# A change to a kernel

A Trainium2 kernel in Tile for eight cores. Each change is traced through the code before it is run; then its result is given, and at the end why.

## The inputs

From the reference program:

~~~python
D_MODEL = 1024
BATCH = 1
SEQ = 1024
DEPTH = 1
D_MIX = 2 * D_MODEL
D_SSD = D_MIX // 2
SSD_HEAD_DIM = 64
SSD_HEADS = D_SSD // SSD_HEAD_DIM
SSD_GROUPS = 4
SSD_STATE = 128
SSD_CONV = 4
SSD_CHUNK = 128
D_POOL = D_MIX - D_SSD
POOL_WINDOWS = (2, 4, 8, 16)
POOL_GROUPS = len(POOL_WINDOWS)
POOL_GROUP_DIM = D_POOL // POOL_GROUPS
D_XBC = D_SSD + 2 * SSD_GROUPS * SSD_STATE
D_IN_PROJ = D_SSD + D_XBC + SSD_HEADS + D_POOL
D_FF = 2816
N_MOD = 9
FFN_RES = 0.5
EPS = 1e-6
kernel_name = "hybrid_ssd_pool_macaron_adaln"
~~~

## The kernel

This version passes the check below. Parts that the changes do not touch are left out, as marked.

~~~python
import numpy as np
import concourse.bass as bass
from concourse import mybir
from concourse.libnrt import PhysicalAddress, get_dma_mask_from_physical, logical_to_physical_core_id
BF = mybir.dt.bfloat16
F32 = mybir.dt.float32
ACT = mybir.ActivationFunctionType
ALU = mybir.AluOpType
AX = mybir.AxisListType
POOL = mybir.EngineType.Pool
NODE = 128
GROUP = [list(range(8))]
ALL8 = ("core_a", "core_b", "hbm")
NW = 16
HALO = 16
NT = 128 * 2 + HALO
NO = 128 + HALO
EPS = 1e-6
KORDER = (0, 2, 1, 3, 4, 6, 5, 7)
INFLIGHT = 4
TA = 64
def input_shard_spec():
    return {
        "w_ada": (None, ALL8, None),
        "c": (None, ALL8),
        "ffn1_w_gate": (None, None, "hbm"),
        "ffn1_w_up": (None, None, "hbm"),
        "ffn1_w_down": (None, "hbm", None),
        "ffn2_w_gate": (None, None, "hbm"),
        "ffn2_w_up": (None, None, "hbm"),
        "ffn2_w_down": (None, "hbm", None),
    }
def phys_of(arm, r):
    lg = arm.logical - arm.logical % 8 + r
    return logical_to_physical_core_id(lg, arm.node_id_4 & 1, trn_type="TRN2")
def pair_send(tc, cc, sem, dst_of, src_of):
    for arm in tc.SwitchCoreId([POOL], n=2 * NODE):
        me = arm.logical % 8
        pd = phys_of(arm, me ^ 1)
        pa = PhysicalAddress.from_phys(pd)
        mask = get_dma_mask_from_physical(arm.pa.phys, pd)
        cc.remote_dma(dst_of(me), src_of(me), remote_sem=sem, pid=pa.pnc, routing_id=pa.rid, dma_engine_mask=mask)
def send_to_root(tc, cc, sem, dst_of, src, acquire):
    for arm in tc.SwitchCoreId([POOL], n=2 * NODE):
        me = arm.logical % 8
        pd = phys_of(arm, 0)
        pa = PhysicalAddress.from_phys(pd)
        if me:
            cc.remote_dma(dst_of(me), src, remote_sem=sem, pid=pa.pnc, routing_id=pa.rid, dma_engine_mask=get_dma_mask_from_physical(arm.pa.phys, pd))
        else:
            n = sum(bin(get_dma_mask_from_physical(phys_of(arm, r), pd)).count("1") for r in range(1, 8))
            cc.wait_inc(sem, n, acquire=acquire)
def kernel(tc, ins, outs):
    nc = tc.nc
    PE, DVE, SC, GP, SP = nc.tensor, nc.vector, nc.scalar, nc.gpsimd, nc.sync
# ... lines 56 to 63 left out
    with ExitStack() as es:
        cpool = es.enter_context(tc.sbuf_pool(name="const", bufs=1))
        wpool = es.enter_context(tc.sbuf_pool(name="wts", bufs=NW))
        work = es.enter_context(tc.sbuf_pool(name="work", bufs=1))
        rot = es.enter_context(tc.sbuf_pool(name="rot", bufs=3))
        psum = es.enter_context(tc.psum_pool(name="psum", bufs=6))
        paux = es.enter_context(tc.psum_pool(name="paux", bufs=2))
        def mm_tile(dt=F32):
            return psum.tile([128, 512 if dt == F32 else 1024], dt, name="mm", tag="mm")
        def aux_tile(dt=F32):
            return paux.tile([128, 512 if dt == F32 else 1024], dt, name="aux", tag="aux")
        rx1 = [work.tile([128, 2, NO], BF, name=f"rx1_{i}") for i in range(4)]
        st_rx = work.tile([128, 8, 132], BF, name="st_rx")
        prev = work.tile([128, 8, 128], BF, name="prev")
        h3p = [work.tile([128, 4, 128], BF, name=f"h3p{i}") for i in range(2)]
        rx2 = [work.tile([128, 8, TA], BF, name=f"rx2_{i}") for i in range(2)]
        fin = [work.tile([128, 8, 512], BF, name=f"fin_{i}") for i in range(2)]
        modA = work.tile([128, 8, 16], F32, name="modA")
        modB = work.tile([128, 8, 24], F32, name="modB")
        modC = work.tile([128, 8, 32], F32, name="modC")
# ... lines 84 to 87 left out
        ones_bf = cpool.tile([128, 128], BF, name="ones_bf")
        GP.memset(ones_bf[:], 1.0)
        wones = cpool.tile([128, 512], BF, name="wones")
        GP.memset(wones[:], 1.0)
        ident = cpool.tile([128, 128], BF, name="ident")
        GP.affine_select(out=ident[:], in_=ones_bf[:], pattern=[[1, 128]], compare_op=ALU.is_equal, fill=0.0, base=0, channel_multiplier=-1)
        epst = cpool.tile([128, 1], F32, name="epst")
        DVE.memset(epst[:], EPS)
        onet = cpool.tile([128, 1], F32, name="onet")
        DVE.memset(onet[:], 1.0)
        wadaA = wpool.tile([128, 2048], BF, name="wadaA", tag="w")
# ... lines 99 to 101 left out
        cvec = cpool.tile([128, 1], BF, name="cvec")
        SC.dma_start(out=cvec[:], in_=ins["c"].rearrange("o p -> p o"))
        SC.preload_act_table_set("natural_log_exp_and_others")
        xA = work.tile([128, 1024], BF, name="xA", tag="F")
        xB = work.tile([128, 1024], BF, name="xB", tag="G")
        xH = work.tile([HALO, 1024], BF, name="xH")
        pbase = (pid // 2) * 256
        hbase = ((pid // 2 + 3) % 4) * 256 + 240
        SP.dma_start(out=xH[:], in_=x2d[bass.ds(hbase, HALO), :])
        SP.dma_start(out=xA[:], in_=x2d[bass.ds(pbase, 128), :])
        SP.dma_start(out=xB[:], in_=x2d[bass.ds(pbase + 128, 128), :])
        v0 = cpool.tile([72, 128], BF, name="v0")
        SC.dma_start(out=v0[:], in_=ins["b_ada"][0].rearrange("(t p) -> t p", p=128))
        v1 = cpool.tile([112, 128], BF, name="v1")
        SC.dma_start(out=v1[0:8, :], in_=ins["ffn1_norm"][0].rearrange("(t p) -> t p", p=128))
        issued = []
        def load(out, in_):
            ins_ = SP.dma_start(out=out, in_=in_).ins
            if len(issued) >= INFLIGHT:
                tc.add_manual_dep(ins_, issued[-INFLIGHT].name, mybir.DependencyInfo(mybir.DependencyClass.Sync, mybir.DependencyReason.DATA), reason="few loads under way")
            issued.append(ins_)
        def load_cols(src, c0, n):
            w = wpool.tile([128, 8, 256], BF, name="wc", tag="w")
            v = src.rearrange("(k p) f -> p k f", p=128)
            if n < 64:
                load(w[:, :, 0:n], v[:, :, c0:c0 + n])
            else:
                for h in range(2):
                    load(w[:, 4 * h:4 * h + 4, 0:n], v[:, 4 * h:4 * h + 4, c0:c0 + n])
            return w
        def load_rows(src, k0, n):
            w = wpool.tile([128, 2, 1024], BF, name="wr", tag="w")
            v = src.rearrange("(k p) f -> p k f", p=128)
            for h in range(n):
                load(w[:, h, :], v[:, k0 + h, :])
            return w
        def keep_warm(n):
            ps = aux_tile()
            for _ in range(n):
                PE.matmul(ps[:], lhsT=ones_bf[:], rhs=wones[:], start=True, stop=True)
        csil = cpool.tile([128, 1], BF, name="csil")
        ctmp = cpool.tile([128, 1], F32, name="ctmp")
        SC.activation(ctmp[:], cvec[:], ACT.Exp, scale=-1.0)
        rcol = cpool.tile([128, 4], F32, name="rcol")
        DVE.memset(rcol[:], 1.0)
        DVE.tensor_scalar_add(ctmp[:], ctmp[:], 1.0)
        DVE.reciprocal(ctmp[:], ctmp[:])
        DVE.tensor_mul(csil[:], cvec[:], ctmp[:])
        modp = cpool.tile([128, 72], F32, name="modp")
        keep_warm(7)
        psm = aux_tile()
        for t in range(16):
            PE.matmul(psm[:, t:t + 1], lhsT=wadaA[:, t * 128:(t + 1) * 128], rhs=csil[:], start=True, stop=True)
        DVE.tensor_copy(modp[:, 0:16], psm[:, 0:16])
        inc = cc.remote_dma_broadcast_einops(modA[:], modp[:, 0:16], remote_sem=sems[0], repeat="R p f -> S p R f")
        cc.wait_inc(sems[0], inc, acquire=[modA[:]])
        xsq = work.tile([128, 1024], BF, name="xsq", tag="sq")
        xsq3 = work.tile([HALO, 1024], BF, name="xsq3", tag="L")
        xsq2 = work.tile([128, 1024], BF, name="xsq2", tag="K")
        SC.activation(xsq[:], xA[:], ACT.Square, accum_out=rcol[:, 0:1])
        DVE.scalar_tensor_tensor(xsq3[:], xH[:], 1.0, xH[:], ALU.mult, ALU.mult, accum_out=rcol[0:HALO, 1:2])
        SC.activation(xsq2[:, 512:1024], xB[:, 512:1024], ACT.Square, accum_out=rcol[:, 3:4])
        DVE.scalar_tensor_tensor(xsq2[:, 0:512], xB[:, 0:512], 1.0, xB[:, 0:512], ALU.mult, ALU.mult, accum_out=rcol[:, 2:3])
        DVE.tensor_add(rcol[:, 2:3], rcol[:, 2:3], rcol[:, 3:4])
        SC.activation(rcol[:, 0:3], rcol[:, 0:3], ACT.Ln, bias=epst[:], scale=1.0 / 1024)
        SC.activation(rcol[:, 0:3], rcol[:, 0:3], ACT.Exp, scale=-0.5)
        DVE.tensor_scalar_mul(xA[:], xA[:], rcol[:, 0:1])
        SC.activation(xB[:, 512:1024], xB[:, 512:1024], ACT.Copy, scale=rcol[:, 2:3])
        DVE.tensor_scalar_mul(xH[:], xH[:], rcol[0:HALO, 1:2])
        DVE.tensor_scalar_mul(xB[:, 0:512], xB[:, 0:512], rcol[:, 2:3])
        vecs = cpool.tile([128, 208], F32, name="vecs")
        psv = aux_tile(BF)
        PE.transpose(psv[:, 0:72], v0[:], ident[0:72, 0:72])
        PE.transpose(psv[:, 72:80], v1[0:8, :], ident[0:8, 0:8])
        DVE.tensor_copy(vecs[:, 0:80], psv[:, 0:80])
        bada = vecs[:, 0:72]
        n1w, mixw, n2w, finw = (vecs[:, 72 + 8 * i:80 + 8 * i] for i in range(4))
        cw = lambda k, t: vecs[:, 104 + 16 * k + t:105 + 16 * k + t]
        cb_ = lambda t: vecs[:, 168 + t:169 + t]
        ssdw = lambda t: vecs[:, 184 + t:185 + t]
        plb = lambda t: vecs[:, 192 + t:193 + t]
        pls = lambda t: vecs[:, 200 + t:201 + t]
        mod = cpool.tile([128, 72], F32, name="mod")
        sc1 = cpool.tile([128, 8], F32, name="sc1")
        DVE.tensor_reduce(out=mod[:, 0:16], in_=modA[:].rearrange("p r f -> p f r"), axis=AX.X, op=ALU.add)
        DVE.tensor_add(mod[:, 0:16], mod[:, 0:16], bada[:, 0:16])
        DVE.scalar_tensor_tensor(sc1[:], mod[:, 8:16], 1.0, n1w, ALU.add, ALU.mult)
        h1 = work.tile([128, 8, NT], BF, name="h1", tag="C")
        keep_warm(12)
        px = [mm_tile(BF) for _ in range(4)]
        pxo = lambda d, a, b: px[d // 2][:, (d % 2) * NT + a:(d % 2) * NT + b]
        for d in range(8):
            cs = slice(d * 128, (d + 1) * 128)
            PE.transpose(pxo(d, 0, HALO), xH[:, cs], ident[0:HALO, 0:HALO])
            PE.transpose(pxo(d, HALO, HALO + 128), xA[:, cs], ident[:])
        for d in KORDER:
            PE.transpose(pxo(d, HALO + 128, NT), xB[:, d * 128:(d + 1) * 128], ident[:])
        for d in KORDER:
            if d // 2 % 2:
                DVE.tensor_scalar(h1[:, d, :], pxo(d, 0, NT), sc1[:, d:d + 1], mod[:, d:d + 1], ALU.mult, ALU.add)
            else:
                SC.activation(h1[:, d, :], pxo(d, 0, NT), ACT.Identity, bias=mod[:, d:d + 1], scale=sc1[:, d:d + 1])
        triu = cpool.tile([128, 128], BF, name="triu")
        GP.affine_select(out=triu[:], in_=ones_bf[:], pattern=[[1, 128]], compare_op=ALU.is_ge, fill=0.0, base=0, channel_multiplier=-1)
        negm = cpool.tile([128, 4, 128], BF, name="negm")
        GP.memset(negm[:], 0.0)
        GP.affine_select(out=negm[:], in_=negm[:], pattern=[[0, 4], [1, 128]], compare_op=ALU.is_ge, fill=-1e30, base=0, channel_multiplier=-1)
        om = cpool.tile([128, 128], BF, name="om")
        GP.memset(om[:], 1.0 / 1024)
        og = cpool.tile([128, 128], BF, name="og")
        GP.memset(og[:], 1.0 / 256)
        sel = cpool.tile([96, 16, 128], BF, name="sel")
        GP.memset(sel[:], 0.0)
        for b in range(3):
            GP.affine_select(out=sel[:], in_=sel[:], pattern=[[1, 16], [0, 128]], compare_op=ALU.not_equal, fill=1.0, base=32 * b, channel_multiplier=-1)
        ah = cpool.tile([128, 2, 32], BF, name="ah")
# ... lines 218 to 220 left out
        hg1 = cpool.tile([128, 8], F32, name="hg1")
        hg3 = cpool.tile([128, 8], F32, name="hg3")
        sc2 = cpool.tile([128, 8], F32, name="sc2")
        sc3 = cpool.tile([128, 8], F32, name="sc3")
        g2 = mod[:, 40:48]
        v2 = cpool.tile([24, 128], BF, name="v2")
        rows = cpool.tile([128, 3, 16], BF, name="rows")
        pc = cpool.tile([128, 513], F32, name="pc")
        dg = cpool.tile([128, 8, 128], BF, name="dg")
        an = cpool.tile([128, 16], F32, name="an")
        xT = work.tile([128, 8, NO], BF, name="xT", tag="A")
        plbs = cpool.tile([128, 8], F32, name="plbs")
        late = {}
        def load_ada(part, c0, n):
            late[part] = []
            for c in range(c0, c0 + n, 16):
                m = min(16, c0 + n - c)
                w = wpool.tile([128, 2048], BF, name="wadaB", tag="w")
                late[part].append((w, c, m))
                for b in range(0, m, 8):
                    load(w[:, b * 128:b * 128 + 1024], ins["w_ada"][0][:, (c + b) * 128:(c + b) * 128 + 1024])
        def late_loads():
            load_ada(0, 16, 24)
            late["xO"] = xO = work.tile([128, 1024], BF, name="xO", tag="F")
            late["xOH"] = xOH = work.tile([HALO, 1024], BF, name="xOH", tag="xH2")
# ... lines 246 to 282 left out
        def late_vectors():
            DVE.tensor_reduce(out=mod[:, 16:40], in_=modB[:].rearrange("p r f -> p f r"), axis=AX.X, op=ALU.add)
            DVE.tensor_add(mod[:, 16:40], mod[:, 16:40], bada[:, 16:40])
            DVE.tensor_scalar_mul(hg1[:], mod[:, 16:24], 0.5)
            DVE.scalar_tensor_tensor(sc2[:], mod[:, 32:40], 1.0, mixw, ALU.add, ALU.mult)
        def last_vectors():
            DVE.tensor_reduce(out=mod[:, 40:72], in_=modC[:].rearrange("p r f -> p f r"), axis=AX.X, op=ALU.add)
            DVE.tensor_add(mod[:, 40:72], mod[:, 40:72], bada[:, 40:72])
            DVE.tensor_scalar_mul(hg3[:], mod[:, 64:72], 0.5)
            DVE.scalar_tensor_tensor(sc3[:], mod[:, 56:64], 1.0, n2w, ALU.add, ALU.mult)
        def diagonals():
            DVE.tensor_mul(plbs[:], vecs[:, 192:200], vecs[:, 200:208])
            dcol = cpool.tile([128, 8], F32, name="dcol")
            dv = rows[:, 2, :].rearrange("p (t two) -> p t two", two=2)
            DVE.tensor_copy(dcol[0:64, :], dv[0:64, :, 0])
            DVE.tensor_copy(dcol[64:128, :], dv[64:128, :, 1])
            for t in range(8):
                DVE.tensor_scalar_mul(dg[:, t, :], ident[:], dcol[:, t:t + 1])
        def gate(act, f, cols, pg, pu):
            n = cols.stop - cols.start
            sg = rot.tile([128, NT], BF, name="sg", tag="sg")
            SC.activation(sg[:, 0:n], pg[:, cols], ACT.Silu)
            DVE.tensor_mul(act[:, f, cols], pu[:, cols], sg[:, 0:n])
        wg, wu, wd = ins["ffn1_w_gate"][0], ins["ffn1_w_up"][0], ins["ffn1_w_down"][0]
        act1 = work.tile([128, 11, NT], BF, name="act1", tag="act")
        cw_ = [(load_cols(wg, 0, 256), load_cols(wu, 0, 256))]
        first = [mm_tile() for _ in range(2)]
        for i, k in enumerate(KORDER):
            for c, p in zip(cw_[0], first):
                PE.matmul(p[:, 0:NT], lhsT=c[:, k, 0:128], rhs=h1[:, k, :], start=(i == 0), stop=(i == 7))
        first += [mm_tile() for _ in range(2)]
        for c, p in zip(cw_[0], first[2:]):
            for k in range(8):
                PE.matmul(p[:, 0:NT], lhsT=c[:, k, 128:256], rhs=h1[:, k, :], start=(k == 0), stop=(k == 7))
        for f in range(2):
            gate(act1, f, slice(0, NT), *first[2 * f:2 * f + 2])
        for f in range(2, 11):
            if f % 2 == 0:
                ncol = 256 if f < 10 else 128
                cg, cu = load_cols(wg, f * 128, ncol), load_cols(wu, f * 128, ncol)
            cols = slice((f % 2) * 128, (f % 2) * 128 + 128)
# ... lines 324 to 332 left out
        tx1 = [work.tile([128, 2, NO], BF, name=f"tx1_{i}") for i in range(4)]
        def down1(i, off, tail=None):
            po = mm_tile()
            for j in range(2):
                d = 2 * i + j
                for k in range(11):
                    PE.matmul(po[:, j * NO:(j + 1) * NO], lhsT=wr[k // 2][:, k % 2, d * 128:(d + 1) * 128], rhs=act1[:, k, bass.ds(off, NO)], start=(k == 0), stop=(k == 10 and tail is None))
                if tail:
                    tail(po[:, j * NO:(j + 1) * NO], j)
            return po
# ... lines 343 to 352 left out
        xo = work.tile([128, 8, NO], F32, name="xo", tag="B")
        sq2 = work.tile([128, 8, NO], BF, name="sq2", tag="sq")
        pss = aux_tile()
        for i in range(4):
            cc.wait_inc(sems[2 + i], 16, acquire=[rx1[i][:]])
        for i in range(4):
            po = down1(i, par * 128, tail=lambda o, j: PE.matmul(o, lhsT=ident[:], rhs=rx1[i][:, j, :], start=False, stop=True))
            for j in range(2):
                d = 2 * i + j
                DVE.scalar_tensor_tensor(xo[:, d, :], po[:, j * NO:(j + 1) * NO], hg1[:, d:d + 1], xT[:, d, :], ALU.mult, ALU.add)
                SC.activation(sq2[:, d, :], xo[:, d, :], ACT.Square)
            for d in (range(2 * i - 2, 2 * i) if i < 3 else range(4, 8)):
                if d >= 0:
                    PE.matmul(pss[:, 0:NO], lhsT=om[:], rhs=sq2[:, d, :], start=(d == 0), stop=(d == 7))
        late_products(1)
        keep_warm(5)
        def rstd(rst, ps):
            SC.activation(rst, ps, ACT.Ln, bias=epst[:])
            SC.activation(rst, rst, ACT.Exp, scale=-0.5)
        def norm_apply(x, n, rst, sc, sh, out_of):
            for d in range(8):
                if d % 2 == 0:
                    t = rot.tile([128, NO], F32, name="xn", tag="xn")
                    DVE.scalar_tensor_tensor(t[:, 0:n], x[:, d, :], sc[:, d:d + 1], rst, ALU.mult, ALU.mult)
                    SC.activation(out_of(d), t[:, 0:n], ACT.Identity, bias=sh[:, d:d + 1])
                else:
                    t = rot.tile([128, NO], F32, name="xp", tag="xp")
# ... lines 380 to 384 left out
        rst2 = work.tile([128, NO], F32, name="rst2", tag="rst")
        rstd(rst2[:], pss[:, 0:NO])
        h2 = work.tile([128, 8, NO], BF, name="h2", tag="H")
# ... lines 388 to 398 left out
        dtv = cpool.tile([128, 16], F32, name="dtv")
        t16 = cpool.tile([128, 16], F32, name="t16")
        dt = cpool.tile([128, 16], F32, name="dt")
        adt = cpool.tile([128, 16], F32, name="adt")
        rr = cpool.tile([96, 128], BF, name="rr")
        nrr = cpool.tile([96, 128], BF, name="nrr")
        rd = cpool.tile([96, 128], F32, name="rd")
        rm = cpool.tile([96, 128], BF, name="rm")
        acs = cpool.tile([128, 32], F32, name="acs")
        dsv = cpool.tile([128, 16], F32, name="dsv")
        zs = work.tile([128, 8, 128], BF, name="zs", tag="G")
        st = work.tile([128, 8, 132], BF, name="st", tag="F")
        def decay_1():
            SC.activation(an[:], rows[:, 1, :], ACT.Exp)
            DVE.tensor_add(dtv[:], pdt[:, 0:16], rows[:, 0, :])
            DVE.scalar_tensor_tensor(t16[:], dtv[:], -1.0, dtv[:], ALU.mult, ALU.min)
            SC.activation(t16[:], t16[:], ACT.Exp)
            SC.activation(t16[:], t16[:], ACT.Ln, bias=onet[:])
        def decay_2():
            DVE.scalar_tensor_tensor(dt[:], dtv[:], 0.0, t16[:], ALU.max, ALU.add)
            DVE.scalar_tensor_tensor(adt[:], dt[:], -1.0, an[:], ALU.mult, ALU.mult)
            DVE.tensor_copy(ah[:, 0, 0:16], adt[:])
            DVE.tensor_sub(ah[:, 1, 0:16], adt[:], ah[:, 0, 0:16])
        def decay_3():
            prw = aux_tile()
            for b in range(3):
                for j in range(2):
                    PE.matmul(prw[32 * b:32 * b + 32, 0:128], lhsT=ah[:, j, :], rhs=triu[:], start=(j == 0), stop=(j == 1))
            DVE.tensor_copy(rr[:], prw[0:96, 0:128])
            DVE.tensor_sub(rd[:], prw[0:96, 0:128], rr[:])
            DVE.tensor_copy(rr[32:64, :], rd[32:64, :])
            DVE.tensor_copy(rm[64:96, :], rd[64:96, :])
            DVE.tensor_sub(rr[64:96, :], rd[64:96, :], rm[64:96, :])
            DVE.tensor_scalar_mul(nrr[:], rr[:], -1.0)
        def decay_4():
            pcs = aux_tile()
            PE.matmul(pcs[:, 0:16], lhsT=rr[:], rhs=sel[:, :, 0], start=True, stop=True)
            PE.matmul(pcs[:, 16:32], lhsT=rr[:, 127:128].broadcast_to([96, 128]), rhs=sel[:, :, 0], start=True, stop=True)
            DVE.tensor_copy(acs[:], pcs[:, 0:32])
            DVE.tensor_sub(dsv[:], acs[:, 16:32], acs[:, 0:16])
            SC.activation(dsv[:], dsv[:], ACT.Exp)
            DVE.tensor_mul(dsv[:], dsv[:], dt[:])
            ae = acs[:, 16:32].rearrange("p (a b) -> p a b", b=2)
            GP.tensor_copy(st[:, :, 128:130], ae)
            GP.tensor_sub(st[:, :, 130:132], ae, st[:, :, 128:130])
        xbc = work.tile([128, 16, 128], BF, name="xbc", tag="C")
        cvs = {}
        def project(t):
            if t % 2 == 0:
                cvs["w"] = load_cols(w_in, 1024 + t * 128, 256)
            ps = mm_tile()
            for k in range(8):
                PE.matmul(ps[:, 0:131], lhsT=cvs["w"][:, k, (t % 2) * 128:(t % 2) * 128 + 128], rhs=h2[:, k, 13:NO], start=(k == 0), stop=(k == 7))
            cvs[t] = ps
        def conv(*ts):
            os = []
            for t in ts:
                if t % 4 == 0:
                    cvs["cv"] = rot.tile([128, 4, 128], F32, name="cv", tag="cv")
                os.append(cvs["cv"][:, t % 4, :])
                SC.activation(os[-1], cvs[t][:, 0:128], ACT.Identity, bias=cb_(t), scale=cw(0, t))
            for k in range(1, 4):
                for t, o in zip(ts, os):
                    DVE.scalar_tensor_tensor(o, cvs[t][:, k:128 + k], cw(k, t), o, ALU.mult, ALU.add)
        def silu(t):
            SC.activation(xbc[:, t:t + 4, :], cvs["cv"][:], ACT.Silu)
        btok = work.tile([128, 4, 128], BF, name="btok", tag="I")
        xdt = work.tile([128, 16, 64], BF, name="xdt", tag="K")
        xds = work.tile([128, 16, 64], BF, name="xds", tag="L")
        ptk = {}
        def token_major(half):
            px = mm_tile(BF)
            for t in range(4):
                PE.transpose(px[:, t * 128:(t + 1) * 128], xbc[:, 4 * half + t, :], ident[:])
            hs = slice(8 * half, 8 * half + 8)
            ptk[half] = px[:, 0:512].rearrange("p (h c) -> p h c", c=64)
            DVE.tensor_mul(xds[:, hs, :], ptk[half], dsv[:, hs].unsqueeze(2).broadcast_to([128, 8, 64]))
        def x_dt(half):
            hs = slice(8 * half, 8 * half + 8)
            DVE.tensor_mul(xdt[:, hs, :], ptk[half], dt[:, hs].unsqueeze(2).broadcast_to([128, 8, 64]))
        def states(half):
            pst = mm_tile()
            for g in (2 * half, 2 * half + 1):
                o = pst[:, (g % 2) * 256:(g % 2) * 256 + 256]
                PE.matmul(o, lhsT=btok[:, g, :], rhs=xds[:, 4 * g:4 * g + 4, :], start=True, stop=True)
            SC.copy(st[:, 4 * half:4 * half + 4, 0:128], pst[:].rearrange("p (a b) -> p a b", b=128))
        u = work.tile([128, 8, NO], F32, name="u", tag="A")
        df = work.tile([128, 8, 128], BF, name="df", tag="M2")
        uw = {}
        def project_u(t):
            if t % 2 == 0:
                uw["w"] = load_cols(w_in, 3088 + t * 128, 256)
            ps = mm_tile()
            a = HALO + 1 - (2, 4, 8, 16)[t // 2]
            for k in range(8):
                PE.matmul(ps[:, a:NO], lhsT=uw["w"][:, k, (t % 2) * 128:(t % 2) * 128 + 128], rhs=h2[:, k, a:NO], start=(k == 0), stop=(k == 7))
            SC.copy(u[:, t, a:NO], ps[:, a:NO])
        def windows(g, eng):
            ug = u[:, 2 * g:2 * g + 2, :]
            cur, lo = ug, HALO + 1 - (2, 4, 8, 16)[g]
            for s in range(g + 1):
                step = 1 << s
                nlo = lo + step if s < g else HALO
                nxt = rot.tile([128, 2, NO], F32, name="pw", tag="pw")
                eng.tensor_add(nxt[:, :, nlo:NO], cur[:, :, nlo:NO], cur[:, :, nlo - step:NO - step])
                cur, lo = nxt, nlo
            pm = rot.tile([128, 2, 128], F32, name="pm", tag="pm")
            eng.tensor_mul(pm[:], cur[:, :, HALO:NO], pc[:, g * 128:(g + 1) * 128].unsqueeze(1).broadcast_to([128, 2, 128]))
            eng.tensor_sub(df[:, 2 * g:2 * g + 2, :], pm[:], ug[:, :, HALO:NO])
        def project_z(t):
            if t % 2 == 0:
                uw["z"] = load_cols(w_in, t * 128, 256)
            for k in range(8):
                PE.matmul(pz2[:, (t % 4) * 128:(t % 4) * 128 + 128], lhsT=uw["z"][:, k, (t % 2) * 128:(t % 2) * 128 + 128], rhs=h2[:, k, HALO:NO], start=(k == 0), stop=(k == 7))
        decay_1()
        project(8)
        project(9)
        pz2 = mm_tile()
        project_z(4)
        project_z(5)
        decay_2()
        decay_3()
        conv(8, 9)
        project_z(6)
        project_z(7)
        decay_4()
        project(10)
        project(11)
        conv(10, 11)
        for i, p in enumerate((pz, pz2)):
            SC.activation(zs[:, 4 * i:4 * i + 4, :], p[:].rearrange("p (a b) -> p a b", b=128), ACT.Silu)
        silu(8)
        project(12)
        project_u(6)
        project(13)
        conv(12, 13)
        project_u(7)
        windows(3, GP)
        project(14)
        project_u(4)
        project(15)
        conv(14, 15)
        silu(12)
        project_u(5)
        windows(2, GP)
        pb = mm_tile(BF)
        for g in range(4):
            PE.transpose(pb[:, g * 128:(g + 1) * 128], xbc[:, 8 + g, :], ident[:])
        SC.copy(btok[:], pb[:, 0:512])
        for t in (0, 2):
            project(t)
            project(t + 1)
            conv(t, t + 1)
        silu(0)
        project(4)
        project(5)
        conv(4, 5)
        token_major(0)
        project(6)
        project(7)
        conv(6, 7)
        silu(4)
        SC.preload_act_table_set("natural_log_exp_and_others")
        states(0)
        x_dt(0)
        project_u(2)
        token_major(1)
        project_u(3)
        states(1)
        inc = cc.remote_dma_broadcast_einops(st_rx[:], st[:], remote_sem=sems[6], rearrange="R p S f -> S p R f")
        cc.wait_inc(sems[6], inc, acquire=[st_rx[:]])
        x_dt(1)
        last_vectors()
        diagonals()
        project_u(0)
        project_u(1)
        dl = cpool.tile([128, 8, 2], F32, name="dl")
        hf = work.tile([128, 8, 128], F32, name="hf", tag="E")
        hb = work.tile([128, 8, 128], BF, name="hb", tag="J")
        DVE.memset(hf[:, 0, :], 0.0)
        DVE.tensor_add(dl[:], st_rx[:, :, 128:130], st_rx[:, :, 130:132])
        SC.activation(dl[:], dl[:], ACT.Exp)
        DVE.tensor_copy(hf[:, 1, :], st_rx[:, 0, 0:128])
        for c in range(1, 7):
            for hh in range(2):
                cs = slice(hh * 64, hh * 64 + 64)
                DVE.scalar_tensor_tensor(hf[:, c + 1, cs], hf[:, c, cs], dl[:, c, hh:hh + 1], st_rx[:, c, cs], ALU.mult, ALU.add)
            if c % 2 == 0:
                a = 0 if c == 2 else c
                SC.copy(hb[:, a:c + 2, :], hf[:, a:c + 2, :])
        inc = cc.remote_dma_broadcast_einops(prev[:], hb[:], remote_sem=sems[7], rearrange="R p S f -> S p R f")
        windows(1, GP)
        windows(0, GP)
        cc.wait_inc(sems[7], inc, acquire=[prev[:]])
        ed = work.tile([128, 16, 128], BF, name="ed", tag="act")
        scb = work.tile([128, 16, 128], BF, name="scb")
        sdb = work.tile([128, 16, 128], BF, name="sdb", tag="D")
        csd = work.tile([128, 16, 128], BF, name="csd", tag="M")
        cbb = work.tile([128, 4, 128], BF, name="cbb")
        pcb = aux_tile()
        for g in range(4):
            PE.matmul(pcb[:, g * 128:(g + 1) * 128], lhsT=xbc[:, 8 + g, :], rhs=xbc[:, 12 + g, :], start=True, stop=True)
        DVE.tensor_copy(cbb[:], pcb[:].rearrange("p (a b) -> p a b", b=128))
        for g in range(4):
            gs = slice(4 * g, 4 * g + 4)
            ps = mm_tile()
            PE.matmul(ps[:], lhsT=ident[:], rhs=negm[:].rearrange("p a b -> p (a b)"), start=True, stop=False)
            PE.matmul(ps[:], lhsT=nrr[:], rhs=sel[:, gs, :].rearrange("p a b -> p (a b)"), start=False, stop=False)
            for j in range(4):
                PE.matmul(ps[:, j * 128:(j + 1) * 128], lhsT=sel[:, 4 * g + j, :], rhs=rr[:], start=False, stop=(j == 3))
            SC.activation(ed[:, gs, :], ps[:].rearrange("p (a b) -> p a b", b=128), ACT.Exp)
            DVE.tensor_mul(scb[:, gs, :], ed[:, gs, :], cbb[:, g, :].unsqueeze(1).broadcast_to([128, 4, 128]))
        for g in range(4):
            gs = slice(4 * g, 4 * g + 4)
            ps = mm_tile()
            for j in range(4):
                PE.matmul(ps[:, j * 128:(j + 1) * 128], lhsT=sel[:, 4 * g + j, :], rhs=rr[:], start=True, stop=True)
            SC.activation(sdb[:, gs, :], ps[:].rearrange("p (a b) -> p a b", b=128), ACT.Exp)
            DVE.tensor_mul(csd[:, gs, :], sdb[:, gs, :], xbc[:, 12 + g, :].unsqueeze(1).broadcast_to([128, 4, 128]))
        pw = wpool.tile([128, 8, 256], BF, name="pwt", tag="w")
        SP.dma_start(out=pw[:], in_=ins["pool_w"][0].rearrange("g (k p) d -> p (g k) d", p=128))
        wo_p = [load_rows(ins["w_out"][0], 8 + k, 2) for k in range(0, 8, 2)]
        wo_s = [load_rows(ins["w_out"][0], k, 2) for k in range(0, 8, 2)]
        yg = work.tile([128, 8, 128], F32, name="yg", tag="B2")
        ysq = work.tile([128, 8, 128], BF, name="ysq", tag="F")
        rn = work.tile([128, 4, 128], F32, name="rn")
        ys = work.tile([128, 8, 128], BF, name="ys", tag="J")
        pys = []
        for half in range(2):
            ps = mm_tile()
            pys.append(ps)
            for t in range(4):
                tt = 4 * half + t
                PE.matmul(ps[:, t * 128:(t + 1) * 128], lhsT=dg[:, tt, :], rhs=xbc[:, tt, :], start=(t == 0), stop=False)
            for t in range(4):
                for j in range(2):
                    h = 8 * half + 2 * t + j
                    PE.matmul(ps[j * 64:(j + 1) * 64, t * 128:(t + 1) * 128], lhsT=xdt[:, h, :], rhs=scb[:, h, :], start=False, stop=False)
        yp = work.tile([128, 8, 128], BF, name="yp", tag="N")
        for g in (0, 1, 3, 2):
            ps = mm_tile()
            for dd in range(2):
                for k in range(2):
                    PE.matmul(ps[:, dd * 128:(dd + 1) * 128], lhsT=pw[:, 2 * g + k, dd * 128:(dd + 1) * 128], rhs=df[:, 2 * g + k, :], start=(k == 0), stop=(k == 1))
            for dd in range(2):
                t = 2 * g + dd
                if g % 2:
                    SC.activation(yp[:, t, :], ps[:, dd * 128:(dd + 1) * 128], ACT.Identity, bias=plbs[:, t:t + 1], scale=pls(t))
                else:
                    DVE.tensor_scalar(yp[:, t, :], ps[:, dd * 128:(dd + 1) * 128], plb(t), pls(t), ALU.add, ALU.mult)
# ... lines 649 to 661 left out
        def group_norm(half):
            for g in (2 * half, 2 * half + 1):
                for k in range(2):
                    PE.matmul(pn[:, g * 128:(g + 1) * 128], lhsT=og[:], rhs=ysq[:, 2 * g + k, :], start=(k == 0), stop=(k == 1))
            hs = slice(2 * half, 2 * half + 2)
            rstd(rn[:, hs, :], pn[:, half * 256:half * 256 + 256].rearrange("p (a b) -> p a b", b=128))
            for t in range(4 * half, 4 * half + 4):
                DVE.scalar_tensor_tensor(ys[:, t, :], yg[:, t, :], ssdw(t), rn[:, t // 2, :], ALU.mult, ALU.mult)
        x2 = work.tile([128, 8, 128], F32, name="x2")
        sq3 = work.tile([128, 8, 128], BF, name="sq3", tag="sq")
# ... lines 672 to 690 left out
        rst3 = work.tile([128, 128], F32, name="rst3", tag="rst")
        rstd(rst3[:], pss3[:, 0:128])
        h3o = [work.tile([128, 4, 128], BF, name=f"h3o{i}") for i in range(2)]
# ... lines 694 to 699 left out
        act2 = work.tile([128, 11, 256], BF, name="act2", tag="act")
# ... lines 701 to 703 left out
        first = [(mm_tile(), mm_tile()) for _ in range(3)]
# ... lines 705 to 725 left out
        xf = work.tile([128, 8, 128], F32, name="xf", tag="B")
        xm = work.tile([128, 8, TA], F32, name="xm", tag="B2")
        tx2 = [work.tile([128, 8, TA], BF, name=f"tx2_{i}") for i in range(2)]
        sqf = work.tile([128, 8, 128], BF, name="sqf", tag="sq")
        xw = work.tile([128, 8, 128], BF, name="xw", tag="H")
        rf = cpool.tile([128, 1], F32, name="rf")
        of = [work.tile([128, 512], BF, name=f"of{i}") for i in range(2)]
        def down2(ds, base, piece, own):
            po = mm_tile()
            for j, d in enumerate(ds):
                o = po[:, j * TA:(j + 1) * TA]
                for k in range(11):
                    PE.matmul(o, lhsT=wr[k // 2][:, k % 2, d * 128:(d + 1) * 128], rhs=act2[:, k, base:base + TA], start=(j == 0 and k == 0), stop=(not own and j == len(ds) - 1 and k == 10))
            if own:
                PE.matmul(po[:, 0:len(ds) * TA], lhsT=ident[:], rhs=rx2[piece][:, ds[0]:ds[-1] + 1, :].rearrange("p a b -> p (a b)"), start=False, stop=True)
            return po
        def to_partner(piece):
            po = down2(range(8), 128 + piece * TA, piece, False)
            SC.copy(tx2[piece][:], po[:].rearrange("p (a b) -> p a b", b=TA))
            pair_send(tc, cc, sems[10 + piece], lambda me: rx2[piece][:], lambda me: tx2[piece][:])
            cc.wait_inc(sems[10 + piece], 16, acquire=[rx2[piece][:]])
        def own_residual(piece):
            ts = slice(piece * TA, piece * TA + TA)
            for h0, n in ((0, 4), (4, 2), (6, 2)):
                hs = slice(h0, h0 + n)
                po = down2(range(h0, h0 + n), piece * TA, piece, True)
                DVE.tensor_mul(xm[:, hs, :], po[:, 0:n * TA].rearrange("p (a b) -> p a b", b=TA), hg3[:, hs].unsqueeze(2).broadcast_to([128, n, TA]))
                DVE.tensor_add(xf[:, hs, ts], xm[:, hs, :], x2[:, hs, ts])
                SC.activation(sqf[:, hs, ts], xf[:, hs, ts], ACT.Square)
                DVE.tensor_mul(xw[:, hs, ts], xf[:, hs, ts], finw[:, hs].unsqueeze(2).broadcast_to([128, n, TA]))
# ... lines 756 to 778 left out
~~~

## The check

Each version is built for the chip and then run in the instruction-level simulator with its race detector on. The run must end, and the outputs must be finite and agree with the reference within bounds. A version can fail by a data race, a semaphore race, a deadlock, NaN or inf, wrong values, a read of memory that it has not written, or a refusal by the build. The simulator fills memory that was never written with NaN and refuses most reads of bytes that still belong to an earlier tile. Tile gives a tile its slot at its first write; tiles of one tag take their slots in the order in which the code first writes them, while other ready work may be reordered; a deadlock over slots is found when the kernel is built.

## Change 1, to the kernel above

~~~diff
--- before.py
+++ after.py
@@ -16,7 +16,6 @@
 NT = 128 * 2 + HALO
 NO = 128 + HALO
 EPS = 1e-6
-KORDER = (0, 2, 1, 3, 4, 6, 5, 7)
 INFLIGHT = 4
 TA = 64
 def input_shard_spec():
@@ -66,6 +65,7 @@
         wpool = es.enter_context(tc.sbuf_pool(name="wts", bufs=NW))
         work = es.enter_context(tc.sbuf_pool(name="work", bufs=1))
         rot = es.enter_context(tc.sbuf_pool(name="rot", bufs=3))
+        rot6 = es.enter_context(tc.sbuf_pool(name="rot6", bufs=6))
         psum = es.enter_context(tc.psum_pool(name="psum", bufs=6))
         paux = es.enter_context(tc.psum_pool(name="paux", bufs=2))
         def mm_tile(dt=F32):
@@ -115,10 +115,15 @@
         v1 = cpool.tile([112, 128], BF, name="v1")
         SC.dma_start(out=v1[0:8, :], in_=ins["ffn1_norm"][0].rearrange("(t p) -> t p", p=128))
         issued = []
+        def after(ins_, other, why):
+            tc.add_manual_dep(ins_, other.name, mybir.DependencyInfo(mybir.DependencyClass.Sync, mybir.DependencyReason.DATA), reason=why)
+        hold = []
         def load(out, in_):
             ins_ = SP.dma_start(out=out, in_=in_).ins
+            if len(issued) == 2 and hold:
+                after(ins_, hold[0], "the gather goes first")
             if len(issued) >= INFLIGHT:
-                tc.add_manual_dep(ins_, issued[-INFLIGHT].name, mybir.DependencyInfo(mybir.DependencyClass.Sync, mybir.DependencyReason.DATA), reason="few loads under way")
+                after(ins_, issued[-INFLIGHT], "few loads under way")
             issued.append(ins_)
         def load_cols(src, c0, n):
             w = wpool.tile([128, 8, 256], BF, name="wc", tag="w")
@@ -152,23 +157,25 @@
         psm = aux_tile()
         for t in range(16):
             PE.matmul(psm[:, t:t + 1], lhsT=wadaA[:, t * 128:(t + 1) * 128], rhs=csil[:], start=True, stop=True)
-        DVE.tensor_copy(modp[:, 0:16], psm[:, 0:16])
+        xsq3 = work.tile([HALO, 1024], BF, name="xsq3", tag="L")
+        DVE.scalar_tensor_tensor(xsq3[:], xH[:], 1.0, xH[:], ALU.mult, ALU.mult, accum_out=rcol[0:HALO, 1:2])
+        hold.append(DVE.tensor_copy(modp[:, 0:16], psm[:, 0:16]).ins)
         inc = cc.remote_dma_broadcast_einops(modA[:], modp[:, 0:16], remote_sem=sems[0], repeat="R p f -> S p R f")
         cc.wait_inc(sems[0], inc, acquire=[modA[:]])
         xsq = work.tile([128, 1024], BF, name="xsq", tag="sq")
-        xsq3 = work.tile([HALO, 1024], BF, name="xsq3", tag="L")
         xsq2 = work.tile([128, 1024], BF, name="xsq2", tag="K")
         SC.activation(xsq[:], xA[:], ACT.Square, accum_out=rcol[:, 0:1])
-        DVE.scalar_tensor_tensor(xsq3[:], xH[:], 1.0, xH[:], ALU.mult, ALU.mult, accum_out=rcol[0:HALO, 1:2])
+        SC.activation(rcol[:, 0:2], rcol[:, 0:2], ACT.Ln, bias=epst[:], scale=1.0 / 1024)
+        SC.activation(rcol[:, 0:2], rcol[:, 0:2], ACT.Exp, scale=-0.5)
         SC.activation(xsq2[:, 512:1024], xB[:, 512:1024], ACT.Square, accum_out=rcol[:, 3:4])
         DVE.scalar_tensor_tensor(xsq2[:, 0:512], xB[:, 0:512], 1.0, xB[:, 0:512], ALU.mult, ALU.mult, accum_out=rcol[:, 2:3])
+        DVE.tensor_scalar_mul(xA[:], xA[:], rcol[:, 0:1])
         DVE.tensor_add(rcol[:, 2:3], rcol[:, 2:3], rcol[:, 3:4])
-        SC.activation(rcol[:, 0:3], rcol[:, 0:3], ACT.Ln, bias=epst[:], scale=1.0 / 1024)
-        SC.activation(rcol[:, 0:3], rcol[:, 0:3], ACT.Exp, scale=-0.5)
-        DVE.tensor_scalar_mul(xA[:], xA[:], rcol[:, 0:1])
+        DVE.tensor_scalar_mul(xH[:], xH[:], rcol[0:HALO, 1:2])
+        SC.activation(rcol[:, 2:3], rcol[:, 2:3], ACT.Ln, bias=epst[:], scale=1.0 / 1024)
+        SC.activation(rcol[:, 2:3], rcol[:, 2:3], ACT.Exp, scale=-0.5)
+        DVE.tensor_scalar_mul(xB[:, 0:512], xB[:, 0:512], rcol[:, 2:3])
         SC.activation(xB[:, 512:1024], xB[:, 512:1024], ACT.Copy, scale=rcol[:, 2:3])
-        DVE.tensor_scalar_mul(xH[:], xH[:], rcol[0:HALO, 1:2])
-        DVE.tensor_scalar_mul(xB[:, 0:512], xB[:, 0:512], rcol[:, 2:3])
         vecs = cpool.tile([128, 208], F32, name="vecs")
         psv = aux_tile(BF)
         PE.transpose(psv[:, 0:72], v0[:], ident[0:72, 0:72])
@@ -190,17 +197,17 @@
         keep_warm(12)
         px = [mm_tile(BF) for _ in range(4)]
         pxo = lambda d, a, b: px[d // 2][:, (d % 2) * NT + a:(d % 2) * NT + b]
-        for d in range(8):
-            cs = slice(d * 128, (d + 1) * 128)
-            PE.transpose(pxo(d, 0, HALO), xH[:, cs], ident[0:HALO, 0:HALO])
-            PE.transpose(pxo(d, HALO, HALO + 128), xA[:, cs], ident[:])
-        for d in KORDER:
-            PE.transpose(pxo(d, HALO + 128, NT), xB[:, d * 128:(d + 1) * 128], ident[:])
-        for d in KORDER:
-            if d // 2 % 2:
-                DVE.tensor_scalar(h1[:, d, :], pxo(d, 0, NT), sc1[:, d:d + 1], mod[:, d:d + 1], ALU.mult, ALU.add)
-            else:
-                SC.activation(h1[:, d, :], pxo(d, 0, NT), ACT.Identity, bias=mod[:, d:d + 1], scale=sc1[:, d:d + 1])
+        def x_transposed(*ds):
+            for d in ds:
+                cs = slice(d * 128, (d + 1) * 128)
+                PE.transpose(pxo(d, 0, HALO), xH[:, cs], ident[0:HALO, 0:HALO])
+                PE.transpose(pxo(d, HALO, HALO + 128), xA[:, cs], ident[:])
+                PE.transpose(pxo(d, HALO + 128, NT), xB[:, cs], ident[:])
+            for d in ds:
+                if d // 2 % 2:
+                    DVE.tensor_scalar(h1[:, d, :], pxo(d, 0, NT), sc1[:, d:d + 1], mod[:, d:d + 1], ALU.mult, ALU.add)
+                else:
+                    SC.activation(h1[:, d, :], pxo(d, 0, NT), ACT.Identity, bias=mod[:, d:d + 1], scale=sc1[:, d:d + 1])
         triu = cpool.tile([128, 128], BF, name="triu")
         GP.affine_select(out=triu[:], in_=ones_bf[:], pattern=[[1, 128]], compare_op=ALU.is_ge, fill=0.0, base=0, channel_multiplier=-1)
         negm = cpool.tile([128, 4, 128], BF, name="negm")
@@ -227,6 +234,8 @@
         rows = cpool.tile([128, 3, 16], BF, name="rows")
         pc = cpool.tile([128, 513], F32, name="pc")
         dg = cpool.tile([128, 8, 128], BF, name="dg")
+        dgc = work.tile([128, 6, 4, 128], BF, name="dgc", tag="M")
+        PECONV = (9, 11, 1, 3, 5, 7)
         an = cpool.tile([128, 16], F32, name="an")
         xT = work.tile([128, 8, NO], BF, name="xT", tag="A")
         plbs = cpool.tile([128, 8], F32, name="plbs")
@@ -290,6 +299,10 @@
             DVE.tensor_add(mod[:, 40:72], mod[:, 40:72], bada[:, 40:72])
             DVE.tensor_scalar_mul(hg3[:], mod[:, 64:72], 0.5)
             DVE.scalar_tensor_tensor(sc3[:], mod[:, 56:64], 1.0, n2w, ALU.add, ALU.mult)
+        def conv_diagonals(i):
+            for t in PECONV[2 * i:2 * i + 2]:
+                for k in range(4):
+                    DVE.tensor_scalar_mul(dgc[:, PECONV.index(t), k, :], ident[:], cw(k, t))
         def diagonals():
             DVE.tensor_mul(plbs[:], vecs[:, 192:200], vecs[:, 200:208])
             dcol = cpool.tile([128, 8], F32, name="dcol")
@@ -307,9 +320,16 @@
         act1 = work.tile([128, 11, NT], BF, name="act1", tag="act")
         cw_ = [(load_cols(wg, 0, 256), load_cols(wu, 0, 256))]
         first = [mm_tile() for _ in range(2)]
-        for i, k in enumerate(KORDER):
-            for c, p in zip(cw_[0], first):
-                PE.matmul(p[:, 0:NT], lhsT=c[:, k, 0:128], rhs=h1[:, k, :], start=(i == 0), stop=(i == 7))
+        def first_products(*ks):
+            for k in ks:
+                for c, p in zip(cw_[0], first):
+                    PE.matmul(p[:, 0:NT], lhsT=c[:, k, 0:128], rhs=h1[:, k, :], start=(k == 0), stop=(k == 7))
+        x_transposed(0, 1)
+        x_transposed(2, 3)
+        x_transposed(4, 5)
+        first_products(0, 2, 1)
+        x_transposed(6, 7)
+        first_products(3, 4, 6, 5, 7)
         first += [mm_tile() for _ in range(2)]
         for c, p in zip(cw_[0], first[2:]):
             for k in range(8):
@@ -361,6 +381,8 @@
                 d = 2 * i + j
                 DVE.scalar_tensor_tensor(xo[:, d, :], po[:, j * NO:(j + 1) * NO], hg1[:, d:d + 1], xT[:, d, :], ALU.mult, ALU.add)
                 SC.activation(sq2[:, d, :], xo[:, d, :], ACT.Square)
+            if i < 3:
+                conv_diagonals(i)
             for d in (range(2 * i - 2, 2 * i) if i < 3 else range(4, 8)):
                 if d >= 0:
                     PE.matmul(pss[:, 0:NO], lhsT=om[:], rhs=sq2[:, d, :], start=(d == 0), stop=(d == 7))
@@ -450,18 +472,30 @@
             for k in range(8):
                 PE.matmul(ps[:, 0:131], lhsT=cvs["w"][:, k, (t % 2) * 128:(t % 2) * 128 + 128], rhs=h2[:, k, 13:NO], start=(k == 0), stop=(k == 7))
             cvs[t] = ps
+        def taps(*ts):
+            for t in ts:
+                if t in PECONV:
+                    cvs[t, 0] = rot6.tile([128, 131], BF, name="cp", tag="cp")
+                    SC.copy(cvs[t, 0][:], cvs[t][:, 0:131])
+                else:
+                    cvs[t, 0] = rot6.tile([128, 128], F32, name="cv", tag="cv")
+                    SC.activation(cvs[t, 0][:], cvs[t][:, 0:128], ACT.Identity, bias=cb_(t), scale=cw(0, t))
         def conv(*ts):
-            os = []
+            for k in range(1, 4):
+                for t in ts:
+                    o = cvs[t, 0][:]
+                    DVE.scalar_tensor_tensor(o, cvs[t][:, k:128 + k], cw(k, t), o, ALU.mult, ALU.add)
+        def pe_conv(t):
+            ps = mm_tile()
+            for k in range(4):
+                PE.matmul(ps[:, 0:128], lhsT=dgc[:, PECONV.index(t), k, :], rhs=cvs[t, 0][:, k:128 + k], start=(k == 0), stop=(k == 3))
+            cvs[t, 1] = ps
+        def silu(*ts):
             for t in ts:
-                if t % 4 == 0:
-                    cvs["cv"] = rot.tile([128, 4, 128], F32, name="cv", tag="cv")
-                os.append(cvs["cv"][:, t % 4, :])
-                SC.activation(os[-1], cvs[t][:, 0:128], ACT.Identity, bias=cb_(t), scale=cw(0, t))
-            for k in range(1, 4):
-                for t, o in zip(ts, os):
-                    DVE.scalar_tensor_tensor(o, cvs[t][:, k:128 + k], cw(k, t), o, ALU.mult, ALU.add)
-        def silu(t):
-            SC.activation(xbc[:, t:t + 4, :], cvs["cv"][:], ACT.Silu)
+                if t in PECONV:
+                    SC.activation(xbc[:, t, :], cvs[t, 1][:, 0:128], ACT.Silu, bias=cb_(t))
+                else:
+                    SC.activation(xbc[:, t, :], cvs[t, 0][:], ACT.Silu)
         btok = work.tile([128, 4, 128], BF, name="btok", tag="I")
         xdt = work.tile([128, 16, 64], BF, name="xdt", tag="K")
         xds = work.tile([128, 16, 64], BF, name="xds", tag="L")
@@ -513,65 +547,105 @@
         decay_1()
         project(8)
         project(9)
+        taps(8, 9)
         pz2 = mm_tile()
         project_z(4)
-        project_z(5)
         decay_2()
         decay_3()
-        conv(8, 9)
+        conv(8)
+        project_z(5)
+        project(10)
+        project(11)
+        taps(10, 11)
+        decay_4()
+        conv(10)
         project_z(6)
         project_z(7)
-        decay_4()
-        project(10)
-        project(11)
-        conv(10, 11)
+        pe_conv(9)
+        pe_conv(11)
         for i, p in enumerate((pz, pz2)):
             SC.activation(zs[:, 4 * i:4 * i + 4, :], p[:].rearrange("p (a b) -> p a b", b=128), ACT.Silu)
-        silu(8)
-        project(12)
+        silu(8, 9, 10, 11)
+        project(0)
+        project(1)
+        taps(0, 1)
+        conv(0)
         project_u(6)
-        project(13)
-        conv(12, 13)
-        project_u(7)
-        windows(3, GP)
-        project(14)
-        project_u(4)
-        project(15)
-        conv(14, 15)
-        silu(12)
-        project_u(5)
-        windows(2, GP)
+        project(2)
+        pe_conv(1)
+        project(3)
+        taps(2, 3)
+        conv(2)
+        silu(0, 1)
         pb = mm_tile(BF)
         for g in range(4):
             PE.transpose(pb[:, g * 128:(g + 1) * 128], xbc[:, 8 + g, :], ident[:])
         SC.copy(btok[:], pb[:, 0:512])
-        for t in (0, 2):
-            project(t)
-            project(t + 1)
-            conv(t, t + 1)
-        silu(0)
+        project_u(7)
+        windows(3, GP)
         project(4)
+        pe_conv(3)
         project(5)
-        conv(4, 5)
-        token_major(0)
+        taps(4, 5)
+        conv(4)
+        silu(2, 3)
+        pe_conv(5)
+        silu(4, 5)
         project(6)
         project(7)
-        conv(6, 7)
-        silu(4)
-        SC.preload_act_table_set("natural_log_exp_and_others")
+        taps(6, 7)
+        token_major(0)
+        conv(6)
+        pe_conv(7)
+        silu(6, 7)
+        project_u(4)
         states(0)
-        x_dt(0)
-        project_u(2)
+        project_u(5)
         token_major(1)
-        project_u(3)
+        project(12)
+        project(13)
         states(1)
         inc = cc.remote_dma_broadcast_einops(st_rx[:], st[:], remote_sem=sems[6], rearrange="R p S f -> S p R f")
         cc.wait_inc(sems[6], inc, acquire=[st_rx[:]])
+        taps(12, 13)
+        conv(12, 13)
+        project(14)
+        project(15)
+        taps(14, 15)
+        conv(14, 15)
+        silu(12, 13, 14, 15)
+        SC.preload_act_table_set("natural_log_exp_and_others")
+        x_dt(0)
         x_dt(1)
+        for t in (2, 3, 0, 1):
+            project_u(t)
         last_vectors()
         diagonals()
-        project_u(0)
-        project_u(1)
+        ed = work.tile([128, 16, 128], BF, name="ed", tag="act")
+        scb = work.tile([128, 16, 128], BF, name="scb")
+        sdb = work.tile([128, 16, 128], BF, name="sdb", tag="D")
+        csd = work.tile([128, 16, 128], BF, name="csd", tag="M")
+        cbb = work.tile([128, 4, 128], BF, name="cbb")
+        pcb = aux_tile()
+        for g in range(4):
+            PE.matmul(pcb[:, g * 128:(g + 1) * 128], lhsT=xbc[:, 8 + g, :], rhs=xbc[:, 12 + g, :], start=True, stop=True)
+        SC.copy(cbb[:], pcb[:].rearrange("p (a b) -> p a b", b=128))
+        def scores(g):
+            gs = slice(4 * g, 4 * g + 4)
+            ps = mm_tile()
+            PE.matmul(ps[:], lhsT=ident[:], rhs=negm[:].rearrange("p a b -> p (a b)"), start=True, stop=False)
+            PE.matmul(ps[:], lhsT=nrr[:], rhs=sel[:, gs, :].rearrange("p a b -> p (a b)"), start=False, stop=False)
+            for j in range(4):
+                PE.matmul(ps[:, j * 128:(j + 1) * 128], lhsT=sel[:, 4 * g + j, :], rhs=rr[:], start=False, stop=(j == 3))
+            SC.activation(ed[:, gs, :], ps[:].rearrange("p (a b) -> p a b", b=128), ACT.Exp)
+            DVE.tensor_mul(scb[:, gs, :], ed[:, gs, :], cbb[:, g, :].unsqueeze(1).broadcast_to([128, 4, 128]))
+        def decayed_c(g):
+            gs = slice(4 * g, 4 * g + 4)
+            ps = mm_tile()
+            for j in range(4):
+                PE.matmul(ps[:, j * 128:(j + 1) * 128], lhsT=sel[:, 4 * g + j, :], rhs=rr[:], start=True, stop=True)
+            SC.activation(sdb[:, gs, :], ps[:].rearrange("p (a b) -> p a b", b=128), ACT.Exp)
+            DVE.tensor_mul(csd[:, gs, :], sdb[:, gs, :], xbc[:, 12 + g, :].unsqueeze(1).broadcast_to([128, 4, 128]))
         dl = cpool.tile([128, 8, 2], F32, name="dl")
         hf = work.tile([128, 8, 128], F32, name="hf", tag="E")
         hb = work.tile([128, 8, 128], BF, name="hb", tag="J")
@@ -587,34 +661,14 @@
                 a = 0 if c == 2 else c
                 SC.copy(hb[:, a:c + 2, :], hf[:, a:c + 2, :])
         inc = cc.remote_dma_broadcast_einops(prev[:], hb[:], remote_sem=sems[7], rearrange="R p S f -> S p R f")
-        windows(1, GP)
-        windows(0, GP)
+        windows(2, GP)
         cc.wait_inc(sems[7], inc, acquire=[prev[:]])
-        ed = work.tile([128, 16, 128], BF, name="ed", tag="act")
-        scb = work.tile([128, 16, 128], BF, name="scb")
-        sdb = work.tile([128, 16, 128], BF, name="sdb", tag="D")
-        csd = work.tile([128, 16, 128], BF, name="csd", tag="M")
-        cbb = work.tile([128, 4, 128], BF, name="cbb")
-        pcb = aux_tile()
         for g in range(4):
-            PE.matmul(pcb[:, g * 128:(g + 1) * 128], lhsT=xbc[:, 8 + g, :], rhs=xbc[:, 12 + g, :], start=True, stop=True)
-        DVE.tensor_copy(cbb[:], pcb[:].rearrange("p (a b) -> p a b", b=128))
+            scores(g)
         for g in range(4):
-            gs = slice(4 * g, 4 * g + 4)
-            ps = mm_tile()
-            PE.matmul(ps[:], lhsT=ident[:], rhs=negm[:].rearrange("p a b -> p (a b)"), start=True, stop=False)
-            PE.matmul(ps[:], lhsT=nrr[:], rhs=sel[:, gs, :].rearrange("p a b -> p (a b)"), start=False, stop=False)
-            for j in range(4):
-                PE.matmul(ps[:, j * 128:(j + 1) * 128], lhsT=sel[:, 4 * g + j, :], rhs=rr[:], start=False, stop=(j == 3))
-            SC.activation(ed[:, gs, :], ps[:].rearrange("p (a b) -> p a b", b=128), ACT.Exp)
-            DVE.tensor_mul(scb[:, gs, :], ed[:, gs, :], cbb[:, g, :].unsqueeze(1).broadcast_to([128, 4, 128]))
-        for g in range(4):
-            gs = slice(4 * g, 4 * g + 4)
-            ps = mm_tile()
-            for j in range(4):
-                PE.matmul(ps[:, j * 128:(j + 1) * 128], lhsT=sel[:, 4 * g + j, :], rhs=rr[:], start=True, stop=True)
-            SC.activation(sdb[:, gs, :], ps[:].rearrange("p (a b) -> p a b", b=128), ACT.Exp)
-            DVE.tensor_mul(csd[:, gs, :], sdb[:, gs, :], xbc[:, 12 + g, :].unsqueeze(1).broadcast_to([128, 4, 128]))
+            decayed_c(g)
+        windows(1, DVE)
+        windows(0, DVE)
         pw = wpool.tile([128, 8, 256], BF, name="pwt", tag="w")
         SP.dma_start(out=pw[:], in_=ins["pool_w"][0].rearrange("g (k p) d -> p (g k) d", p=128))
         wo_p = [load_rows(ins["w_out"][0], 8 + k, 2) for k in range(0, 8, 2)]
@@ -635,7 +689,7 @@
                     h = 8 * half + 2 * t + j
                     PE.matmul(ps[j * 64:(j + 1) * 64, t * 128:(t + 1) * 128], lhsT=xdt[:, h, :], rhs=scb[:, h, :], start=False, stop=False)
         yp = work.tile([128, 8, 128], BF, name="yp", tag="N")
-        for g in (0, 1, 3, 2):
+        for g in (3, 1, 0, 2):
             ps = mm_tile()
             for dd in range(2):
                 for k in range(2):
~~~

### Trace

1. Hunks in order.
- `KORDER` is deleted.
- Pool `rot6`, `bufs=6`, is added. It later holds tags `cp` ([128,131] bf16) and `cv` ([128,128] fp32).
- `after` and `hold` are added: load number 2 gets a dependency on `hold[0]`.
- The `xsq3` square moves before the `modp` copy, and `rcol` normalisation splits into columns 0:2 and 2:3.
- The `px` transposes become `x_transposed(*ds)`, interleaved with `first_products` (tag `mm`, 6 slots).
- `dgc` [128,6,4,128] bf16 is added on tag `M`, with `PECONV` and `conv_diagonals`, called for i=0,1,2.
- `conv` splits into `taps`, `conv`, `pe_conv`, `silu`.
- The project/u/z schedule is reordered; tiles 12..15 now come after the state broadcast on `sems[6]`.
- `ed`, `scb`, `sdb`, `csd`, `cbb`, `pcb` are declared earlier, and the scores become functions.
- `windows(2, GP)` moves between send and wait of `sems[7]`; `windows(1)` and `windows(0)` move to DVE.
- The pool-output order becomes (3,1,0,2).

2. `KORDER`: all three printed uses are rewritten. Left-out lines are marked as untouched by the change; no printed line names it afterwards.

3. `hold`: could load 2 wait on something behind it on SP? The first printed calls of `load` are in `cw_`, after `hold.append(...)`. `load_cols(wg, 0, 256)` makes loads 0 and 1; load 2 is the first half of `wu`. It waits for the DVE copy of `psm`, which needs `wadaA`, `csil` and, by DVE order, `xH`. `xH` is issued on SP earlier, and `wadaA` is declared earlier (its load is left out). None of these needs load 2 or later. No cycle. Later loads wait on `issued[-4]`, always earlier.

4. `rcol`: column 0 comes from the Square on `xA`, column 1 rows 0:16 from `xsq3`, other rows from the memset 1.0. `Ln` then `Exp` on 0:2 follow both. Column 2 gets the half sum, then `tensor_add` with column 3, then `Ln` and `Exp`, then both `xB` scalings. Every multiply reads a finished column. The `xA` scaling follows the Square that reads raw `xA`; each half of `xB` is squared before it is scaled. `xsq3` on tag `L` is still written before `xds`.

5. `x_transposed`: for d=0,1 the six transposes go to `px[0]`, columns 0:272 and 272:544 of a 1024-column bf16 bank, then ScalarE evacuates both. For 2,3 `px[1]` goes to VectorE, for 4,5 `px[2]` to ScalarE, for 6,7 `px[3]` to VectorE. Each call writes its bank fully before its readers. Transposes do not accumulate, so clearing of bits is harmless.
Slots in first-write order: px0, px1, px2, first0, first1, px3: six of six. The next pair needs px0 and px1, whose readers are already behind.

6. `first_products(0, 2, 1)` then `(3, 4, 6, 5, 7)`: is any k lost, or `start` not first? The order is 0,2,1,3,4,6,5,7: eight distinct values. `start=(k == 0)` falls on the first and `stop=(k == 7)` on the last. `h1` at 0,1,2 is written by the first two `x_transposed` calls, and 3,4,5 by earlier calls too. The two sums own separate banks, which the Trainium skill on PSUM requires for two open groups with a start flag each on the same quadrants.

7. Does moving the `xA`, `xB` readers later cross a reuse of tags `F`, `G`? `xO` on `F` is written in `late_loads`, whose call is not printed. Its loads come after the first weights by its role, but the call line is left out. `zs` (`G`) and `st` (`F`) are far later. Nothing printed conflicts.

8. `conv_diagonals`: who writes `cw`, i.e. `vecs[:, 104:168]`? Printed writes cover 0:80; the rest lies in left-out `late_transposes`. `v1` has 112 rows, giving columns 72:184, so `mixw` (80:88) and all of `cw` are rows of the same tile. `late_vectors` needs `mixw` and makes `hg1`, which the same `down1` loop reads before `conv_diagonals(0)`. This strongly suggests, without showing it, that `cw` is ready. i=0 builds (9,11), i=1 (1,3), i=2 (5,7): six indices, 24 diagonals, all of `dgc`. Operands are SBUF bf16 with an fp32 [128,1] scalar, legal on VectorE.

9. Tag `M`: `dgc` is first written in the `down1` loop and last read in `pe_conv(7)`. `csd` is first written in `decayed_c(0)`, later in code. Declaring `csd` earlier takes no slot. No wait runs backwards. `ed` (`act`) and `sdb` (`D`) likewise keep their first writes.

10. `pe_conv` arithmetic: `project` fills `ps[:, 0:131]`; `taps` copies exactly 131 columns to `cp`. k=0 reads 0:128, k=3 reads 3:131, all written. The diagonal times the shifted row gives cw(k)·x[k:k+128], and `silu` adds `bias=cb_(t)`. That equals the old sum with input and weight rounded to bf16, accumulated in fp32 PSUM. The odd bf16 start is element-aligned, as the SBUF page of the Trainium skill demands. `start` and `stop` are at k=0 and k=3.

11. `rot6` slots: `cp` serves 9,11,1,3,5,7, six tiles for six slots. `cv` serves 8,10,0,2,4,6, then 12,13,14,15 reuse slots of 8,10,0,2, all read by earlier `silu` calls. Keys `cvs[t]`, `cvs[t,0]`, `cvs[t,1]` and `cvs["w"]` do not clash. Each even `project` is followed by its odd partner before another even one: (8,9), (10,11), (0,1), (2,3), (4,5), (6,7), (12,13), (14,15). The u and z pairs hold too.

12. `mm` occupancy, first trips: pz, 8, 9, pz2, 10, 11 is six. `pe_conv(9)` needs a seventh: tile 9 was freed by `taps(8, 9)`, and 8 by `conv(8)`, both before. `pe_conv(11)` finds 8 or 11 freed. `pz` and `pz2` end at the `zs` activations. Is any tile held by a reader after the requester?
Middle: at `pe_conv(1)`, 0 is freed by `conv(0)`, 1 by `taps`, u6 by its copy; 2 and the new tile remain. `project(3)` fits.
End: `ptk[0]` and `ptk[1]` live until `x_dt`, with 12, 13 and `pst`: five. `conv(12, 13)` precedes `project(14)`, so the count then is four before `x_dt`. The four `project_u` tiles are freed one by one.

13. State path: `token_major(0)` needs xbc 0..3, written by `silu(0, 1)` and `silu(2, 3)`; `token_major(1)` needs 4..7, from `silu(4, 5)` and `silu(6, 7)`. `btok` needs 8..11, before `pb`. `dsv` and the extra `st` columns come from `decay_4`, before. Thus the broadcast sends a complete `st`. xbc 12..15 are finished before `pcb` and `decayed_c`. Waits on `sems[6]` and `sems[7]` still have one send each, and no count changes.

14. Windows: u 4,5 precede `windows(2, GP)`; u 0..3 precede `windows(1, DVE)` and `windows(0, DVE)`. All `df` groups precede the yp loop, so (3,1,0,2) only permutes. Operands are SBUF from partition 0, legal on both engines and free of the two-quadrant VectorE condition. The `pw` slots, three, turn over in code order: each step reads only the previous tile.

15. Space: tag `M` grows by at most 2048 bytes from `csd`'s 4096. `rot6` adds 6×512 + 6×262 = 4644. Removing `rot` `cv` frees 3×2048 = 6144. The net is about 0.5 KiB before padding; the total cannot be formed from the printed lines.

16. Weighing: no fault is found. The riskiest new access is `conv_diagonals` reading `cw` early; its writer is left out, but `hg1` and `mixw` from the same `v1` are consumed in that loop. For the reused `M` slot, code order from `pe_conv(7)` to `decayed_c(0)` closes it. Remaining doubts are the unseen `late_*` calls and the exact space. The forecast is a pass.

Verdict before the run: it passes the check (chance of passing: 82 in 100).

### Result

The version passed the check.

## Why change 1 passed

A near version deadlocked:

~~~text
concourse.bass_interp.DeadlockException: Deadlock detected!
Tile cv_2524 (needed by I-2525, InstActivation from kernel.py::481) is waiting for a slot of tag 'cv' (without tag= or offset=, a tile's tag is its name) of pool 'rot' (bufs=3); all of that tag's slots are held by cv_2491, cv_2493, cv_2522.
Tile mm_2565 (needed by I-2566, InstMatmult from kernel.py::527) is waiting for a slot of tag 'mm' (without tag= or offset=, a tile's tag is its name) of pool 'psum' (bufs=6); all of that tag's slots are held by mm_2408, mm_2458, mm_2504, mm_2513, mm_2542, mm_2552.
[cut]
~~~

From that version to this one:

~~~diff
--- before.py
+++ after.py
@@ -66,4 +66,5 @@
         work = es.enter_context(tc.sbuf_pool(name="work", bufs=1))
         rot = es.enter_context(tc.sbuf_pool(name="rot", bufs=3))
+        rot6 = es.enter_context(tc.sbuf_pool(name="rot6", bufs=6))
         psum = es.enter_context(tc.psum_pool(name="psum", bufs=6))
         paux = es.enter_context(tc.psum_pool(name="paux", bufs=2))
@@ -234,5 +235,5 @@
         pc = cpool.tile([128, 513], F32, name="pc")
         dg = cpool.tile([128, 8, 128], BF, name="dg")
-        dgc = work.tile([128, 6, 4, 128], BF, name="dgc", tag="D2")
+        dgc = work.tile([128, 6, 4, 128], BF, name="dgc", tag="M")
         PECONV = (9, 11, 1, 3, 5, 7)
         an = cpool.tile([128, 16], F32, name="an")
@@ -475,8 +476,8 @@
             for t in ts:
                 if t in PECONV:
-                    cvs[t, 0] = rot.tile([128, 131], BF, name="cp", tag="cp")
+                    cvs[t, 0] = rot6.tile([128, 131], BF, name="cp", tag="cp")
                     SC.copy(cvs[t, 0][:], cvs[t][:, 0:131])
                 else:
-                    cvs[t, 0] = rot.tile([128, 128], F32, name="cv", tag="cv")
+                    cvs[t, 0] = rot6.tile([128, 128], F32, name="cv", tag="cv")
                     SC.activation(cvs[t, 0][:], cvs[t][:, 0:128], ACT.Identity, bias=cb_(t), scale=cw(0, t))
         def conv(*ts):
@@ -563,4 +564,6 @@
         pe_conv(9)
         pe_conv(11)
+        for i, p in enumerate((pz, pz2)):
+            SC.activation(zs[:, 4 * i:4 * i + 4, :], p[:].rearrange("p (a b) -> p a b", b=128), ACT.Silu)
         silu(8, 9, 10, 11)
         project(0)
@@ -569,6 +572,4 @@
         conv(0)
         project_u(6)
-        for i, p in enumerate((pz, pz2)):
-            SC.activation(zs[:, 4 * i:4 * i + 4, :], p[:].rearrange("p (a b) -> p a b", b=128), ACT.Silu)
         project(2)
         pe_conv(1)
@@ -589,4 +590,6 @@
         conv(4)
         silu(2, 3)
+        pe_conv(5)
+        silu(4, 5)
         project(6)
         project(7)
@@ -594,7 +597,6 @@
         token_major(0)
         conv(6)
-        pe_conv(5)
         pe_conv(7)
-        silu(4, 5, 6, 7)
+        silu(6, 7)
         project_u(4)
         states(0)
~~~

The place nearest to breaking is the `cv` tag at the last convolutions. `taps(12, 13)` and `taps(14, 15)` write four fp32 tiles, and only `silu(12, 13, 14, 15)`, after both, reads them for the last time. Four slots must be free at once.

The passing version takes them from `rot6` with `bufs=6`. The order there is 8, 10, 0, 2, 4, 6, 12, 13, 14, 15, so the last four reuse the slots of 8, 10, 0 and 2, whose `silu` calls stand earlier.

The near version took `cv` from `rot` with `bufs=3`. Its message names cv_2491, cv_2493 and cv_2522 as holders and cv_2524 as waiting. Counting ids back from I-2525, these are tiles 12, 13, 14 and 15. Tile 15 needs the slot of 12, which is released by a `silu` later in the code, likely behind I-2525 on ScalarE.

The full `mm` tag follows from it: by the same count its holders are the two `ptk` tiles, projections 14 and 15, and u 2 and 3, with u 0 waiting for releases that likely stand behind the stuck activation.

The deciding rule, from the message and Tile's slot rule, is that a tile keeps its slot until its last access, here its last reader, which likely stands behind the waiting write on ScalarE. The earlier kernel put four t in one [128, 4, 128] tile, so three slots sufficed.

On a chip. No chip run of this version is shown, and a pass in the simulator leaves that open.

The trace in hindsight. The forecast was right. Step 11 decided it: ten `cv` tiles over six slots, the last four reusing those of 8, 10, 0 and 2 after their `silu` calls, recounts correctly. Step 12's end count of four `mm` tiles after `project(15)` also holds.

Step 16 is false in "`hg1` and `mixw` from the same `v1` are consumed in that loop": `hg1` comes from `mod[:, 16:24]`, which is built from `modB` and `bada` (`vecs[:, 0:72]`, from `v0`), and `mixw` is read in `late_vectors` for `sc2`. Step 1 is false in "tiles 12..15 now come after the state broadcast": `project(12)` and `project(13)` stand before `states(1)` and the broadcast, and only their `taps`, `conv` and `silu`, with all of 14 and 15, come after it.

Steps 7 and 8 rested on left-out lines and step 15 had no total; the pass settles the `cw` read, the `F` reuse and the space for this build and simulator.

To carry over. When one tile that holds several pieces is split into a tile per piece, count the tiles written before the first release and compare that with the pool's `bufs`; here the group of four before one `silu` call sets the minimum at four.
